# A change to a kernel

A Trainium2 kernel in raw Bass. Each change is traced through the code before it is run; then its result is given, and at the end why.

## The inputs

From the reference program:

~~~python
D_MODEL = 2048
BATCH = 1
SEQ = 512
DEPTH = 1
DEC_BATCH = 8
DEC_SEQ = 1
PAST_LEN = 4096
PAGE_SIZE = 128
D_MIX = D_MODEL
D_RET = D_MIX // 2
D_ATT = D_MIX - D_RET
HEAD_DIM = 128
N_RET_HEADS = D_RET // HEAD_DIM
N_ATT_HEADS = D_ATT // HEAD_DIM
N_KV_HEADS = 2
N_GROUP = N_ATT_HEADS // N_KV_HEADS
D_KV = N_KV_HEADS * HEAD_DIM
N_IDX_HEADS = 16
D_IDX = 128
TOPK_MAX = 256
RET_CHUNK = 128
Q_BLOCK = 128
ROPE_BASE = 10000.0
NORM_EPS = 1e-6
SPLITS = (D_RET, D_RET, D_RET, D_RET, D_ATT, D_KV, D_KV, D_ATT, N_IDX_HEADS * D_IDX, D_IDX, N_IDX_HEADS)
D_IN_PROJ = 4 * D_RET + 2 * D_ATT + 2 * D_KV + N_IDX_HEADS * D_IDX + D_IDX + N_IDX_HEADS
kernel_name = "hymba_retention_dsa_step"
_drawn_inputs = setup_inputs
def setup_inputs(seed: int = 0) -> dict:
    key = jax.random.key(seed)
    ks = jax.random.split(key, 12)
    n_pages = PAST_LEN // PAGE_SIZE
    n_used = DEC_BATCH * n_pages
    n_phys = n_used + (n_used + 3) // 4
    f32 = jnp.float32
    x_prompt = jax.random.normal(ks[0], (BATCH, SEQ, D_MODEL), f32)
    x_sample = jax.random.normal(ks[1], (DEC_BATCH, DEC_SEQ, D_MODEL), f32)
    cache_k = jax.random.normal(ks[2], (DEPTH, n_phys, PAGE_SIZE, N_KV_HEADS, HEAD_DIM), f32)
    cache_v = jax.random.normal(ks[3], (DEPTH, n_phys, PAGE_SIZE, N_KV_HEADS, HEAD_DIM), f32)
    cache_kidx = jax.random.normal(ks[4], (DEPTH, n_phys, PAGE_SIZE, D_IDX), f32)
    state_ret = jax.random.normal(ks[5], (DEPTH, DEC_BATCH, N_RET_HEADS, HEAD_DIM, HEAD_DIM), f32)
    page_table = jax.random.permutation(ks[6], n_phys)[:n_used].reshape(DEC_BATCH, n_pages).astype(jnp.int32)
    norm_g = 1.0 + 0.02 * jax.random.normal(ks[7], (DEPTH, D_MODEL), f32)
    w_in = jax.random.normal(ks[8], (DEPTH, D_MODEL, D_IN_PROJ), f32) * (D_MODEL ** -0.5)
    ret_norm_g = 1.0 + 0.02 * jax.random.normal(ks[9], (DEPTH, N_RET_HEADS, HEAD_DIM), f32)
    w_out = jax.random.normal(ks[10], (DEPTH, D_MIX, D_MODEL), f32) * (D_MIX ** -0.5)
    final_norm_g = 1.0 + 0.02 * jax.random.normal(ks[11], (D_MODEL,), f32)
    return {"x_prompt": x_prompt, "x_sample": x_sample, "cache_k": cache_k, "cache_v": cache_v,
            "cache_kidx": cache_kidx, "state_ret": state_ret, "page_table": page_table,
            "norm_g": norm_g, "w_in": w_in, "ret_norm_g": ret_norm_g, "w_out": w_out,
            "final_norm_g": final_norm_g}
def setup_inputs(seed=0):
    import zlib
    import numpy as np
    out = dict(_drawn_inputs(seed))
    spreads = {}
    factors = {}
    for name, (base, spread) in spreads.items():
        noise = np.random.default_rng([zlib.crc32(name.encode()), seed]).standard_normal(out[name].shape)
        drawn = base * np.exp(spread * noise) if base else spread * noise
        out[name] = __import__('jax').numpy.asarray(drawn.astype(out[name].dtype))
    for name, factor in factors.items():
        out[name] = (out[name] * factor).astype(out[name].dtype)
    return out
~~~

## The kernel

This version passes the check below. Parts that the changes do not touch are left out, as marked.

~~~python
import concourse.bass as bass
from concourse import mybir
from concourse.alu_op_type import AluOpType as ALU
from contextlib import ExitStack
F32 = mybir.dt.float32
F32R = mybir.dt.float32r
I32 = mybir.dt.int32
U32 = mybir.dt.uint32
ACT = mybir.ActivationFunctionType
AXX = mybir.AxisListType.X
P = 128
DM = 2048
T = 512
NS = 8
NT = T + NS
CUT = 2 * P
ARRIVAL = (0, 1, 4, 2, 3)
KT = DM // P
KC = KT // 2
NH = 8
NKV = 2
NG = NH // NKV
NIH = 16
# ... lines 24 to 27 left out
SELS = 256
# ... lines 29 to 31 left out
SCALE = P ** -0.5
NB_IN, NB = 35, 43
QT = T // P
SEG = {2: 0, 0: 384, 1: 512, 3: 768}
SEGW = 1280
LASTC = DM - 256
SEC = 4
SKEY = PAST // SEC
SPG = PAGES // SEC
# ... lines 41 to 46 stand in the diff
G3 = 72
def build(nc, x_prompt, x_sample, cache_k, cache_v, cache_kidx, state_ret, page_table, norm_g, w_in,
          ret_norm_g, w_out, final_norm_g, c_ident, c_rot, c_tri, c_bias, c_cols, c_eye,
          y_prompt, y_sample, nk_p, nv_p, nki_p, st_p, nk_s, nv_s, nki_s, st_s):
    ctx = ExitStack()
    with ctx:
        def sb(name, shape, dt=F32):
            return ctx.enter_context(nc.sbuf_tensor(name, shape, dt))
        def sem(name):
            return ctx.enter_context(nc.semaphore(name))
        Hh = sb("Hh", [P, KT, NT], F32R)
        Hl = sb("Hl", [P, KT, NT], F32R)
        Wraw = sb("Wraw", [P, 2, KC, 256])
        Wh = sb("Wh", [P, 2, KC, 256], F32R)
        Wl = sb("Wl", [P, 2, KC, 256], F32R)
        mix = sb("mix", [P, KT, NT])
        mix_at = nc.sbuf_base - 4 * KT * NT
        ident = sb("ident", [P, P])
# ... lines 65 to 78 left out
        st4 = sb("st4", [P, 64])
# ... lines 80 to 88 left out
        at = {}
        def place(name, shape, dt, off):
            n = 4
            for s in shape[1:]:
                n *= s
            off = (off + 31) // 32 * 32
            assert off + n <= room, (name, off, n, room)
            at[name] = (off, n)
            return nc.alloc_sbuf_tensor_at(name, shape, dt, offset=base + off), off + n
        XT, o = place("XT", [P, 5, DM], F32, 0)
        junk, o = place("junk", [P, DM], F32, o)
        gn, o = place("gn", [KT + NH, P], F32, o)
        ptb, o = place("ptb", [P, NS, PAGES], I32, o)
        scores, o = place("scores", [NS * SEC, SKEY + 4], F32, 0)
        cand, _ = place("cand", [NS, SEC * SELS], F32, 0)
        best, o = place("best", [NS * SEC, SELS], F32, o)
# ... lines 105 to 109 left out
        bm, o = place("bm", [P, SEGW], F32, persist)
        after_bm = o
        kiT, o = place("kiT", [P, NT], F32, o)
# ... lines 113 to 120 stand in the diff
        pidf, o3 = place("pidf", [P, NS, SEC], F32, o3)
# ... lines 122 to 132 stand in the diff
        kg, o = place("kg", [P, 4, 256], F32, 0)
        vg, o = place("vg", [P, 4, 256], F32, o)
        nkb, o = place("nkb", [P, 2, 2, 256], F32, o)
# ... lines 136 to 139 left out
        XS, _ = place("XS", [P, 2, NT], F32, o)
        vx, _ = place("vx", [G3, NS, P], F32R, o)
        XW, o = place("XW", [P, 2, NT], F32, o + 8 * NT)
        kq, o = place("kq", [P, 2, T], F32, o)
# ... lines 144 to 158 left out
        sidf, _ = place("sidf", [NS, SELS], F32, at["bterm"][0])
# ... lines 160 to 166 left out
        Ys, o = place("Ys", [NS, DM], F32, o)
        gfb, o = place("gfb", [P, DM], F32, o)
# ... lines 169 to 173 left out
        gb = nc.alloc_sbuf_tensor_at("gb", [P, DM], F32, offset=mix_at + 4 * KT * 288)
        grow = nc.alloc_sbuf_tensor_at("grow", [1, DM], F32, offset=mix_at + 4 * KT * 160)
        bank = [ctx.enter_context(nc.psum_tensor(f"bank{i}", [P, 512], F32)) for i in range(8)]
        def turned_tile(v, r):
            return bank[4 + v % 4][:, :].rearrange("p (k t) -> p k t", k=4)[:, :, 0:r]
        s_const = sem("s_const"); s_ident = sem("s_ident"); s_gin = sem("s_gin"); s_ptab = sem("s_ptab")
        x_in = [sem(f"x_in{i}") for i in range(5)]
        x_sq = sem("x_sq"); st4_set = sem("st4_set"); g_tr = sem("g_tr"); g_row = sem("gain_row_in"); ones_set = sem("ones_set"); g_mm = sem("gain_rows_mm"); x_norm = sem("x_norm"); x_tr = sem("x_tr")
        h_hi = sem("h_hi"); h_lo = sem("h_lo")
        w_in_sem = [sem("w_landed0"), sem("w_landed1")]
        w_hi = sem("w_hi"); w_lo = sem("w_lo"); a_used = sem("chunk_a_used")
        acc_done = sem("acc_done"); acc_free = sem("acc_free")
        dch = sem("dve_chain"); ach = sem("act_chain"); pch = sem("pool_chain")
        st_out = sem("stores_done"); kin_out = sem("index_keys_stored")
# ... lines 188 to 194 stand in the diff
        al_mm = sem("al_mm"); al_bias = sem("al_bias"); al_max = sem("al_max"); al_exp = sem("al_exp")
        p_ready = sem("p_ready"); at_tr = sem("at_tr"); at_ev = sem("at_ev"); av_mm = sem("av_mm"); av_mix = sem("av_mix")
        rot_done = sem("rot_done")
        kn_tr = sem("kn_tr"); kn_ev = sem("kn_ev"); sT_mm = sem("sT_mm"); am_ready = sem("am_ready")
        vn_tr = sem("vn_tr"); vs_tr = sem("vs_tr"); vn_ev = sem("vn_ev"); vx_ready = sem("vx_ready"); u_mm = sem("u_mm"); s_ready = sem("s_ready")
        us_mm = sem("us_mm"); sn_ready = sem("sn_ready"); sp_in = sem("sp_in"); ro_mm = sem("ro_mm"); ro_stat = sem("ro_stat")
        ro_nrm = sem("ro_nrm"); os_ev = sem("os_ev"); rn_tr = sem("rn_tr"); rn_mix = sem("rn_mix"); ros_mm = sem("ros_mm")
        st_s_out = sem("st_s_out"); st_p_out = sem("st_p_out")
        gs_tr = sem("gs_tr"); gs_n = sem("gs_n")
        l1_done = sem("l1_done"); bn_done = sem("bn_done"); brow_ready = sem("brow_ready"); cand_in = sem("cand_in"); tab_out = sem("tab_out")
        s_pti = sem("s_pti"); sel_f = sem("sel_f"); sel_tr = sem("sel_tr"); posu_ready = sem("posu_ready")
        rowf_in = sem("rowf_in"); row_ready = sem("row_ready"); nkb_in = [sem("new_keys_in"), sem("new_values_in")]
        kg_in = sem("kg_in"); vg_in = sem("vg_in")
        kg_fix = sem("kg_fix"); vg_fix = sem("vg_fix"); sk_tr = sem("sk_tr"); sk_ev = sem("sk_ev"); sl_mm = sem("sl_mm")
        sl_max = sem("sl_max"); sl_exp = sem("sl_exp"); sp_ready = sem("sp_ready"); spt_tr = sem("spt_tr"); spt_ev = sem("spt_ev")
        so_mm = sem("so_mm"); so_acc = sem("so_acc"); so_tr = sem("so_tr"); so_mix = sem("so_mix")
        pads_zero = sem("pads_zero"); kp_done = sem("k_pad_done"); vp_done = sem("v_pad_done"); qz_done = sem("q_windows_done"); vs_ev = sem("vs_ev"); m_hi = sem("m_hi"); ms_hi = sem("m_samples_hi"); ms_lo = sem("m_samples_lo"); m_lo = sem("m_lo_even"); m_lo2 = sem("m_lo_odd")
        y_res = sem("y_res"); y_tr = sem("y_tr"); y_add = sem("y_add"); y_sq = sem("y_sq"); y_gain = sem("y_gain"); y_rs = sem("y_rs")
        fin_act = sem("fin_act"); fin_dve = sem("fin_dve")
# ... lines 214 to 262 left out
        def _(sp):
# ... lines 264 to 316 left out
            for s in range(SEC):
                sp.dma_start(cand[:, SELS * s:SELS * s + SELS], best[NS * s:NS * s + NS, :]).then_inc(cand_in, 16)
# ... lines 319 to 359 left out
            sp.wait_ge(m_lo, KC)
            sp.wait_ge(m_lo2, KC)
            sp.dma_start(Y[:, :, :], x_prompt[0].rearrange("(t p) m -> p t m", p=P)).then_inc(y_res, 16)
            sp.dma_start(Ys[:, :], x_sample.rearrange("b o m -> (b o) m")).then_inc(y_res, 16)
            sp.dma_start(gfb[:, :], final_norm_g.partition_broadcast(P)).then_inc(y_res, 16)
            weight_loop(NB_IN + 2, NB)
            for i, by_act, by_dve in ((0, 1, 1), (1, 1, 3), (2, 2, 4), (3, 2, 6)):
                sp.wait_ge(fin_act, by_act)
# ... lines 368 to 373 stand in the diff
            sp.wait_ge(st_p_out, 16 * NH)
            sp.wait_ge(st_s_out, 16 * NH)
        @block.scalar
        def _(act):
# ... lines 378 to 382 left out
            def hi(n, a, step=None):
                v = step or Known(n - 1)
                act.wait_ge(w_in_sem[a], v(16, landed(n) - 16 * (n - 1)))
                if n == 0:
                    nc.scalar.activation(W0h[:, KC * a:KC * a + KC, 0:P + NIH], Wraw[:, a, :, 0:P + NIH],
                                         ACT.Copy).then_inc(w_hi, 1)
# ... lines 389 to 391 left out
                nc.scalar.activation(Wh[:, a, :, :], Wraw[:, a, :, :], ACT.Copy).then_inc(w_hi, 1)
            def index_queries(step):
                for t in range(2):
                    act.wait_ge(acc_done, step(4, 2 * t + 2))
                    nc.scalar.activation(mix[:, bass.ds(step(2, t - 2), 1), LATE],
                                         bank[2 * t][:, 0:NLATE].unsqueeze(1), ACT.Copy).then_inc(acc_free, 2)
            def output_columns(step):
                for i in range(4):
                    t, half = i // 2, i % 2
                    act.wait_ge(acc_done, step(4, i + 1))
                    if i == 0:
                        act.wait_ge(y_tr, step(3, -3 * NB_IN))
                    nc.scalar.activation(yT[:, t, part_tokens(half)], bank[i][:, 0:part_width(half)],
                                         ACT.Copy).then_inc(acc_free, 1)
            def evacuate(n, which=range(4)):
                if n == 0:
                    for i in range(2):
                        act.wait_ge(acc_done, i + 1)
                        nc.scalar.activation(kiT[:, part_tokens(i)], bank[i][:, 0:part_width(i)], ACT.Copy).then_inc(acc_free, 1)
                    act.wait_ge(acc_done, 4)
                    nc.scalar.activation(wiT[0:2 * NIH, LATE], bank[2][0:2 * NIH, 0:NLATE], ACT.Copy).then_inc(acc_free, 2)
                    return
                if indexing(n):
                    for t in range(2):
                        act.wait_ge(acc_done, 4 * n + 2 * t + 2)
                        nc.scalar.activation(mix[:, 2 * (n - 1) + t, LATE], bank[2 * t][:, 0:NLATE],
                                             ACT.Copy).then_inc(acc_free, 2)
                    return
                for place_ in which:
# ... lines 421 to 425 left out
                    act.wait_ge(acc_done, 4 * n + place_ + 1)
# ... lines 427 to 434 left out
                    elif n < NB_IN:
# ... lines 436 to 443 left out
                        elif t == 0:
                            if i == 0 and h:
                                act.wait_ge(vn_tr, h)
                            if half:
                                nc.scalar.activation(pads[:, 1, :].rearrange("p (g x) -> p g x", x=8)[:, 0:9:4, :],
                                                     bank[i][:, w - NS:w].unsqueeze(1).to_broadcast([P, 3, NS]),
                                                     ACT.Copy).then_inc(vp_done, 1)
# ... lines 451 to 458 left out
            def squares(i, c):
# ... lines 460 to 465 left out
                nc.scalar.activation(junk[0:r, :], XT[0:r, i, :], ACT.Square,
                                     accum_out=st4[0:r, c:c + 1]).then_inc(x_sq, 1)
            def high(pos, which=range(4)):
                i = ARRIVAL[pos]
                for g in which:
                    v = 4 * pos + g
                    act.wait_ge(x_tr, v + 1)
                    nc.scalar.activation(Hh[:, 4 * g:4 * g + 4, tok(i)], turned_tile(v, rows(i)),
                                         ACT.Copy).then_inc(h_hi, 1)
# ... lines 475 to 495 left out
            nc.scalar.activation(kin[:, 0:QT, :].rearrange("p t d -> p (t d)"), bank[4][:, :], ACT.Copy).then_inc(ki_ev, 1)
            act.wait_ge(ki_tr, 2)
            nc.scalar.activation(kin[0:NS, QT, :], bank[5][0:NS, 0:P], ACT.Copy).then_inc(ki_ev, 1)
            act.wait_ge(ki_tr, 3)
            nc.scalar.activation(wn[:, 1:QT, :], bank[6][:, NIH:NIH * QT].rearrange("p (t c) -> p t c", c=NIH),
                                 ACT.Copy, scale=NIH ** -0.5 * SCALE).then_inc(ki_ev, 1)
            act.wait_ge(ki_tr, 4)
            nc.scalar.activation(wn[0:NS, QT, :], bank[7][0:NS, 0:NIH], ACT.Copy,
                                 scale=NIH ** -0.5 * SCALE).then_inc(ki_ev, 1)
            act.wait_ge(ki_ev, 2)
            act.dma_start(nki_p[0, 0].rearrange("(t p) d -> p t d", p=P), kin[:, 0:QT, :]).then_inc(kin_out, 16)
            act.dma_start(nki_s[0].rearrange("b o d -> b (o d)"), kin[0:NS, QT, :]).then_inc(kin_out, 16)
# ... lines 508 to 524 left out
            nc.scalar.activation(wsel[:, :, :].rearrange("p g (s x) -> p g s x", s=SEC)[:, :, :, 0:NS],
                                 bank[0][:, 0:2 * NS].rearrange("p (g b) -> p g b", g=2).unsqueeze(2).to_broadcast([P, 2, SEC, NS]),
                                 ACT.Copy).then_inc(wsel_ready, 1)
            act.wait_ge(si_acc, n_si)
            def keys_out(u):
# ... lines 530 to 532 left out
                nc.scalar.activation(kT[:, u % 6, :], bank[3 + u % 3][:, :], ACT.Copy).then_inc(kt_ev, 1)
            def relu_group(G):
                act.wait_ge(kq_mm, G + 1)
                if G >= 2:
# ... lines 537 to 543 stand in the diff
                for u in range(4 * G + 4, 4 * G + 7):
                    if u < 64:
                        keys_out(u)
# ... lines 547 to 551 left out
            for half in range(2):
                nc.scalar.activation(scores[:, 0:SKEY].rearrange("b (p h q) -> b h q p", h=2, q=KPR // 2)[:, half],
                                     bank[half][32 * half:32 * half + NS * SEC, 0:T].rearrange("b (q p) -> b q p", q=KPR // 2),
                                     ACT.Copy).then_inc(sc_out, 1)
            nc.scalar.activation(scores[:, SKEY:SKEY + 1], bank[2][0:NS * SEC, 0:1], ACT.Identity,
                                 bias=cols[0:NS * SEC, 6, 0:1]).then_inc(sc_out, 1)
            for n in (9, 10):
                hi(n + 1, 0)
                if n == 9:
                    act.wait_ge(sc_out, 3)
                evacuate(n)
                hi(n + 1, 1)
            for m in range(4):
# ... lines 565 to 567 left out
                nc.scalar.activation(dst[:, 0:QT, c], bank[4 + m % 2][:, :].rearrange("p (t d) -> p t d", t=QT),
                                     ACT.Copy).then_inc(kv_ev, 1)
                act.wait_ge(kv_tr, 2 * m + 2)
                nc.scalar.activation(dst[0:NS, QT, c], bank[6 + m % 2][0:NS, 0:P], ACT.Copy).then_inc(kv_ev, 1)
            def exps(h):
                for j, t in enumerate((2, 0, 1, 3)):
                    act.wait_ge(al_max, 4 * h + j + 1)
                    r = pb[:, SEG[t]:SEG[t] + P * (t + 1)]
                    nc.scalar.activation(r, r, ACT.Exp, bias=st4[:, 8 + t:9 + t],
                                         accum_out=st4[:, 12 + t:13 + t]).then_inc(al_exp, 1)
            def turned(h):
                if h:
                    act.wait_ge(av_mm, h)
                for j, (a, w) in enumerate(((0, 512), (512, 256), (768, 512))):
                    act.wait_ge(at_tr, 3 * h + j + 1)
                    nc.scalar.activation(pT[:, a:a + w], bank[4 + j][:, 0:w], ACT.Copy).then_inc(at_ev, 1)
# ... lines 584 to 593 left out
            def normalise(h):
                for c in range(4):
                    act.wait_ge(ro_stat, 4 * h + 4)
                    nc.scalar.activation(nrm[:, c, :], bank[4][:, P * c:P * c + P], ACT.Identity,
                                         bias=st4[:, 24 + c:25 + c], scale=st4[:, 20 + c:21 + c]).then_inc(ro_nrm, 1)
            def mix_high(k):
                nc.scalar.activation(Hh[:, k, 0:T], mix[:, k, 0:T], ACT.Copy).then_inc(m_hi, 1)
            def samples_high(k0):
                nc.scalar.activation(Hh[:, k0:k0 + KC, T:NT], mix[:, k0:k0 + KC, T:NT], ACT.Copy).then_inc(ms_hi, 1)
            act.wait_ge(st_out, 64)
            for h in range(NH):
# ... lines 605 to 608 left out
                if 0 < h - HP <= 4:
                    for i in range(2):
                        act.wait_ge(sk_tr, 2 * (h - HP - 1) + i + 1)
                        nc.scalar.activation(skT[:, i, :], bank[7 - i][:, :], ACT.Copy).then_inc(sk_ev, 1)
# ... lines 613 to 618 left out
                if 0 < h - HP <= 4:
                    act.wait_ge(sl_max, h - HP)
                    nc.scalar.activation(sprob[:, :], sprob[:, :], ACT.Exp, bias=st4[:, 33:34],
                                         accum_out=st4[:, 34:35]).then_inc(sl_exp, 1)
                hi(n + 2, 0)
                act.wait_ge(kn_tr, 2 * h + 1)
                nc.scalar.activation(kn[:, :, :].rearrange("p c d -> p (c d)"), bank[4][:, :], ACT.Copy,
                                     scale=cols[:, 1, h:h + 1]).then_inc(kn_ev, 1)
                act.wait_ge(kn_tr, 2 * h + 2)
                nc.scalar.activation(kst[:, :], bank[5][0:G3, 0:P], ACT.Copy, scale=SCALE)
                nc.scalar.activation(raws[64:G3, :], bank[5][64:G3, 0:P], ACT.Copy, scale=SCALE).then_inc(kn_ev, 1)
# ... lines 630 to 643 left out
                nc.scalar.activation(raws[32:40, :], bank[5][32:40, 0:P], ACT.Copy).then_inc(vs_ev, 1)
                evacuate(n + 1, (3,))
                act.wait_ge(vn_tr, h + 1)
                nc.scalar.activation(vn[:, :, :].rearrange("p c d -> p (c d)"), bank[7][:, :], ACT.Copy).then_inc(vn_ev, 1)
# ... lines 648 to 659 left out
            def y_squares(k, which=range(5), step=None):
                v = step or Known(k + NB_IN + 1)
                c, k_ = bass.ds(v(256, -256 * (NB_IN + 1)), 256), v(1, -NB_IN - 1)
                for i in which:
                    r = rows(i)
                    act.wait_ge(y_add, v(3, i // 2 + 1 - 3 * (NB_IN + 1)))
                    nc.scalar.activation(mix[0:r, 4 + i, 0:256], Y[:, i, c] if i < QT else Ys[:, c], ACT.Square,
                                         accum_out=ysq[0:r, i, bass.ds(k_, 1)]).then_inc(y_sq, 1)
            def y_scale(i):
                act.wait_ge(y_rs, i // 2 + 1)
                act.wait_ge(y_gain, 7)
                nc.scalar.activation(Y[:, i, 0:LASTC], Y[:, i, 0:LASTC], ACT.Copy, scale=st4[:, 40 + i:41 + i]).then_inc(fin_act, 1)
# ... lines 672 to 674 left out
            act.wait_ge(m_lo, KC)
            act.wait_ge(m_lo2, KC)
            with act.Fori(NB_IN + 1, NB - 1) as n:
                m = NB_IN + 1
                step = Step(act, n, (16, landed(m + 1) - 16 * m), (1, 0), (4, 1), (4, 2), (4, 3), (4, 4), (3, -3 * NB_IN),
# ... lines 680 to 686 left out
            evacuate(NB - 1, (2,))
            y_squares(7, (0, 1))
            y_scale(0)
# ... lines 690 to 695 stand in the diff
                v = step or Known(n)
                pool.wait_ge(w_hi, v(2, a + 1))
                nc.gpsimd.tensor_tensor(Wl[:, a, :, :], Wraw[:, a, :, :], Wh[:, a, :, :].bitcast(F32),
# ... lines 699 to 705 left out
            for a in range(2):
                pool.wait_ge(w_hi, a + 1)
                k = slice(KC * a, KC * a + KC)
# ... lines 709 to 711 left out
            pool.wait_ge(x_norm, 5)
            lo_loop(1, 10)
            cpages = cache_kidx[0].rearrange("n (r q) d -> (n r) (q d)", q=KPR)
# ... lines 715 to 726 stand in the diff
            def new_keys(j):
                nc.gpsimd.dma_start(nkb[:, 0, :, :].rearrange("p b c -> p (b c)"),
                                    nk_s[0, 2 * j:2 * j + 2].rearrange("b o c d -> (b o c d)").partition_broadcast(P)
                                    ).then_inc(nkb_in[0], 16)
            def selected(buf, rows_of, j, landed_):
                for i in range(2):
                    for half in range(2):
                        m = half * NS + 2 * j + i
                        nc.gpsimd.indirect_dma_start(buf[:, 2 * i + half, :], None, rows_of, bass.IndirectOffsetOnAxis(
                            ap=rowu[:, m:m + 1], axis=0)).then_inc(landed_, 16)
            def candidate_rows(which):
                for m in which:
                    nc.gpsimd.indirect_dma_start(rowf[:, m:m + 1], None, row_table, bass.IndirectOffsetOnAxis(
                        ap=posu[:, m:m + 1], axis=0)).then_inc(rowf_in, 16)
            def rotary(h, t):
                pool.wait_ge(acc_free, 4 * (19 + 2 * h) + 2 * t + 2)
                nc.gpsimd.tensor_tensor(XS[:, t, :], XS[:, t, :], rot[:, 0, :], ALU.mult).then_inc(pch, 1)
                nc.gpsimd.tensor_tensor(XW[:, t, :], XW[:, t, :], rot[:, 1, :], ALU.mult).then_inc(pch, 1)
# ... lines 745 to 750 left out
                nc.gpsimd.tensor_tensor(kq[:, t, :], XS[:, t, 0:T], XW[:, t, 0:T], ALU.add).then_inc(rot_done, 1)
                if h == 0:
                    pool.wait_ge(pads_zero, 1)
                if t == 0:
                    nc.gpsimd.tensor_tensor(pads[:, 0, :].rearrange("p (g x) -> p g x", x=8)[:, 0:9:4, :],
                                            XS[:, 0, T:NT].unsqueeze(1).to_broadcast([P, 3, NS]),
                                            XW[:, 0, T:NT].unsqueeze(1).to_broadcast([P, 3, NS]), ALU.add).then_inc(kp_done, 1)
# ... lines 758 to 784 left out
            def mix_low(half):
                for i in range(KC * half, KC * half + KC, 2):
                    k = ktile(NB_IN, half, i % KC)
                    pool.wait_ge(m_hi, i + 1)
                    nc.gpsimd.tensor_tensor(Hl[:, k, 0:T], mix[:, k, 0:T], Hh[:, k, 0:T].bitcast(F32),
                                            ALU.subtract).then_inc(m_lo, 1)
            lo(35, 0)
            mix_low(0)
            lo(35, 1)
            mix_low(1)
            def gain(v):
# ... lines 796 to 802 stand in the diff
                step = Step(pool, n, (2, 1), (2, 2), (256, -256 * 37), (5, 5 - 5 * 37))
                lo(n, 0, step=step)
# ... lines 805 to 808 left out
        def _(dve):
# ... lines 810 to 835 left out
            def scale(i):
                r = rows(i)
                v_.scalar_tensor_tensor(XT[0:r, i, :], XT[0:r, i, :], st4[0:r, column(i):column(i) + 1], gb[0:r, :],
                                        ALU.mult, ALU.mult).then_inc(x_norm, 1)
# ... lines 840 to 847 left out
            v_.memset(st4[:, 2:3], 1.0).then_inc(st4_set, 1)
# ... lines 849 to 872 left out
            v_.tensor_scalar(pidx[:, :, :], pidf[:, :, :], float(RPP), cols[:, 5, 0:1], ALU.mult, ALU.add).then_inc(pidx_ready, 1)
# ... lines 874 to 880 left out
            v_.tensor_copy(QS[:, :].rearrange("p (b x) -> p b x", x=32)[:, :, 0:NIH],
                           mix[:, :, T:NT].rearrange("p h b -> p b h")).then_inc(qs_ready, 1)
# ... lines 883 to 952 left out
            def topk(m):
                for _ in range(m):
                    k = done[0]
                    done[0] += 1
                    if k < L1:
                        first_level(k)
                    elif k < L1 + ROWS:
                        candidate_rows(k - L1)
                    elif k < 2 * L1 + ROWS:
                        second_level(k - L1 - ROWS)
                    elif k == 2 * L1 + ROWS:
                        link(v_.tensor_copy(sidf[:, :], besti[0:NS, :]))
                        v_.tensor_scalar(sidf[:, :], sidf[:, :], cols[0:NS, 6, 1:2], None, ALU.add).then_inc(sel_f, 1)
            def logits(h):
# ... lines 967 to 976 left out
                for j, t in enumerate((2, 0, 1, 3)):
# ... lines 978 to 980 left out
                    v_.tensor_scalar(r, r, st4[:, 16 + t:17 + t], None, ALU.mult).then_inc(p_ready, 1)
            def gate(h):
                dve.wait_ge(av_mm, h + 1)
                dve.wait_ge(acc_free, 4 * (12 + 2 * (h // 2)) + 4)
                v_.tensor_tensor(mix[:, NH + h, 0:T], bank[7][:, :], mix[:, NH + h, 0:T], ALU.mult).then_inc(av_mix, 1)
# ... lines 986 to 1002 left out
            def stats(h):
# ... lines 1004 to 1016 left out
                v_.scalar_tensor_tensor(q(24), mv[:, :, 0], -1.0, q(20), ALU.mult, ALU.mult).then_inc(ro_stat, 4)
            def gated(h):
                dve.wait_ge(rn_tr, h + 1)
                v_.scalar_tensor_tensor(mix[:, h, 0:T], bank[6][:, :], gret[:, h:h + 1], mix[:, h, 0:T],
                                        ALU.mult, ALU.mult).then_inc(rn_mix, 1)
# ... lines 1022 to 1035 left out
            def sample_gate(c):
# ... lines 1037 to 1039 left out
                v_.tensor_tensor(r, o_, r, ALU.mult).then_inc(so_mix, 1)
# ... lines 1041 to 1050 left out
            def sample_softmax(j):
                dve.wait_ge(sl_mm, j + 1)
                link(v_.tensor_scalar(sprob[:, :], bank[7][:, 0:SELS], SCALE, None, ALU.mult))
                link(v_.tensor_reduce(st4[:, 33:34], sprob[:, :], AXX, ALU.max))
                v_.tensor_scalar(st4[:, 33:34], st4[:, 33:34], -1.0, None, ALU.mult).then_inc(sl_max, 1)
                dve.wait_ge(sl_exp, j + 1)
# ... lines 1057 to 1064 stand in the diff
            def samples_low(k0, n):
                dve.wait_ge(ms_hi, n)
                v_.tensor_tensor(Hl[:, k0:k0 + KC, T:NT], mix[:, k0:k0 + KC, T:NT], Hh[:, k0:k0 + KC, T:NT].bitcast(F32),
                                 ALU.subtract).then_inc(ms_lo, 1)
            for h in range(NH):
# ... lines 1070 to 1073 left out
                    dve.wait_ge(sel_tr, 1)
                    v_.tensor_copy(posu[:, :], bank[7][:, 0:2 * NS]).then_inc(posu_ready, 1)
                topk(4)
# ... lines 1077 to 1083 stand in the diff
                    topk(22)
                if h == NH - 1:
                    mix_low(0)
# ... lines 1087 to 1103 left out
                v_.tensor_tensor(vx[:, :, :], vst[:, :].bitcast(F32).unsqueeze(1).to_broadcast([G3, NS, P]),
                                 eye[:, :].unsqueeze(2).to_broadcast([G3, NS, P]), ALU.mult).then_inc(vx_ready, 1)
                dve.wait_ge(sT_mm, h + 1)
                v_.scalar_tensor_tensor(am[:, :, :], bank[6][:, :].rearrange("p (c i) -> p c i", c=4), cols[:, 0, h:h + 1],
                                        tri[:, :].unsqueeze(1).to_broadcast([P, 4, P]), ALU.mult, ALU.mult).then_inc(am_ready, 1)
# ... lines 1109 to 1112 left out
                for c in range(1, 4):
                    dve.wait_ge(s_ready, 4 * h + c)
                    v_.scalar_tensor_tensor(stt[:, c, :], stt[:, c - 1, :], cols[:, 4, h:h + 1],
                                            bank[4][:, P * c:P * c + P], ALU.mult, ALU.add).then_inc(s_ready, 1)
                dve.wait_ge(sp_in, 16 * (h + 1))
                for j in range(2):
                    dve.wait_ge(us_mm, 2 * h + j + 1)
                    r = sp_[:, 4 * j:4 * j + 4, :].rearrange("p b e -> p (b e)")
                    v_.scalar_tensor_tensor(r, r, float(1.0 - 2.0 ** (-5 - h)), bank[(5, 7)[j]][:, :],
                                            ALU.mult, ALU.add).then_inc(sn_ready, 1)
                topk(8 if h != HP - 1 else 6 * SELS)
# ... lines 1124 to 1128 left out
                    new_token(1, h - HP - 1)
                if 0 <= h - HP < 4:
                    new_token(0, h - HP)
# ... lines 1132 to 1137 stand in the diff
            dve.wait_ge(ro_nrm, 4 * NH)
            link(v_.tensor_scalar(st4[:, 28:29], mv[:, 0, 1:2], EPS, None, ALU.add))
            rsqrt(st4[:, 28:29])
# ... lines 1141 to 1153 stand in the diff
                c = bass.ds(v(256, 0), 256)
                for j in which:
                    dve.wait_ge(y_tr, v(3, j + 1))
# ... lines 1157 to 1159 left out
                    else:
                        ins = v_.tensor_tensor(Ys[:, c], Ys[:, c], bank[6][0:NS, 0:256], ALU.add)
                    ins.then_inc(y_add, 1)
            def y_rsqrt(a, b):
                s = st4[:, 40 + a:40 + b]
                link(v_.tensor_reduce(s, ysq[:, a:b, :], AXX, ALU.add))
                link(v_.tensor_scalar(s, s, 1.0 / DM, EPS, ALU.mult, ALU.add))
                rsqrt(s, y_rs)
            def last_block(i):
                r = Y[:, i, LASTC:DM]
                v_.scalar_tensor_tensor(r, r, st4[:, 40 + i:41 + i], gfb[:, LASTC:DM], ALU.mult, ALU.mult).then_inc(fin_dve, 1)
            def other_blocks(i):
                v_.tensor_scalar(Y[:, i, 0:LASTC], Y[:, i, 0:LASTC], st4[:, 40 + i:41 + i], None, ALU.mult).then_inc(fin_dve, 1)
# ... lines 1173 to 1180 left out
            dve.wait_ge(y_gain, 7)
            other_blocks(1)
            y_block(Known(7), (1, 2))
            dve.wait_ge(y_sq, 40)
            y_rsqrt(2, 5)
            dve.wait_ge(y_rs, 2)
# ... lines 1187 to 1193 stand in the diff
            def part(n, a, i, step=None):
                v = step or Known(n)
                t, half = i // 2, i % 2
# ... lines 1197 to 1200 left out
                for k in range(KC):
                    kk = ktile(n, a, k)
                    if n == NB_IN and i == 0:
                        pe.wait_ge(m_lo2 if k % 2 else m_lo, (KC * a + k) // 2 + 1)
                    if n == NB_IN and half == 1 and k == 0:
                        pe.wait_ge(ms_lo, a + 1)
                    wh, wl = Wh[:, a, k, tile_cols(t)], Wl[:, a, k, tile_cols(t)]
                    mm(bank[i][:, 0:w], wh, Hh[:, kk, s], start=(a == 0 and k == 0), stop=False)
                    mm(bank[i][:, 0:w], wh, Hl[:, kk, s], start=False, stop=False)
                    last = mm(bank[i][:, 0:w], wl, Hh[:, kk, s], start=False, stop=(a == 1 and k == KC - 1))
# ... lines 1211 to 1221 stand in the diff
            def turn(out, in_, k=P):
                return nc.tensor.transpose(out, in_, ident[0:k, 0:k])
            pe.wait_ge(g_row, 16)
# ... lines 1225 to 1230 stand in the diff
                r = rows(i)
                pe.wait_ge(x_norm, pos + 1)
                for g in range(4):
                    v = 4 * pos + g
                    if v >= 4:
                        pe.wait_ge(h_lo, v - 3)
                    for k in range(4):
                        c = P * (4 * g + k)
                        last = turn(bank[4 + v % 4][:, P * k:P * k + r], XT[0:r, i, c:c + P], r)
# ... lines 1240 to 1251 stand in the diff
                for k in range(KC * a, KC * a + KC):
                    wh = W0h[:, k, 0:P]
                    mm(out, wh, Hh[:, k, s], start=(k == 0), stop=False)
# ... lines 1255 to 1257 left out
            def index_weights(s):
                out = bank[2][0:2 * NIH, s.start - P:s.stop - P]
                for k in range(KT):
                    wi = W0h[:, k, P:P + 2 * NIH]
# ... lines 1262 to 1278 stand in the diff
            index_weights(slice(CUT, NT)).then_inc(acc_done, 2)
            chunk(1, 0)
            chunk(1, 1)
            for t in range(QT):
                last = turn(bank[4][:, P * t:P * t + P], kiT[:, tok(t)])
            last.then_inc(ki_tr, 1)
            turn(bank[5][0:NS, 0:P], kiT[:, T:NT]).then_inc(ki_tr, 1)
            for t in range(1, QT + 1):
                out = bank[6][:, NIH * t:NIH * t + NIH] if t < QT else bank[7][0:NS, 0:NIH]
                for g in range(2):
                    last = mm(out, wiT[0:2 * NIH, tok(t)], ident[0:2 * NIH, NIH * g:NIH * g + NIH], start=(g == 0), stop=(g == 1))
# ... lines 1290 to 1298 left out
            for t in range(1, QT):
                for h in range(NIH):
# ... lines 1301 to 1303 left out
                    mm(bank[4 + i % 4][:, 0:w], mix[:, h, tok(t)], kiT[:, 0:w], start=True, stop=True).then_inc(si_mm, 1)
                    i += 1
            pe.wait_ge(ws_ready, 1)
            for g in range(2):
                last = turn(bank[0][:, NS * g:NS * g + NS], wsT[:, g, :, :].rearrange("a b h -> a (b h)"), NS)
            last.then_inc(ws_tr, 1)
            pe.wait_ge(si_relu, i)
            pe.wait_ge(qs_ready, 1)
            qs = QS[:, :].rearrange("p (b m) -> p b m", b=NS)
# ... lines 1313 to 1324 stand in the diff
                if G >= 2:
                    pe.wait_ge(sc_relu, G - 1)
                for j in range(4):
                    last = mm(bank[6 + G % 2][32 * j:32 * j + 32, :], qs[:, 4 * (G // 2 % 2) + j, :], kT[:, (4 * G + j) % 6, :],
                              start=True, stop=True, tile_position=(0, 32 * j))
                last.then_inc(kq_mm, 1)
            def row_product(G):
# ... lines 1332 to 1334 left out
                mm(bank[half][32 * half:32 * half + NS * SEC, :], wsel[:, g, NS * SEC * s:NS * SEC * s + NS * SEC],
                   (wiT, relu2)[half][:, 0:T], start=(G < 2), stop=(G >= 14), tile_position=(0, 32 * half)).then_inc(sc_row, 1)
# ... lines 1337 to 1352 left out
            for g in range(2):
                for j in range(4):
                    b = 4 * g + j
                    last = mm(bank[6][32 * j:32 * j + 32, g:g + 1], qs[:, b, :], kiT[:, T + b:T + b + 1],
                              start=True, stop=True, tile_position=(0, 32 * j))
            last.then_inc(kq_mm, 1)
            pe.wait_ge(sc_relu, 17)
            for g in range(2):
# ... lines 1361 to 1367 stand in the diff
            pe.wait_ge(acc_free, 44)
            for m in range(4):
# ... lines 1370 to 1372 left out
                for t in range(QT):
                    last = turn(bank[4 + m % 2][:, P * t:P * t + P], src[:, tok(t)])
                last.then_inc(kv_tr, 1)
                turn(bank[6 + m % 2][0:NS, 0:P], src[:, T:NT]).then_inc(kv_tr, 1)
# ... lines 1377 to 1416 left out
            def outputs(h):
                pe.wait_ge(am_ready, h + 1)
                pe.wait_ge(s_ready, 4 * h + 4)
                for c in range(4):
                    o_ = bank[4][:, P * c:P * c + P]
                    last = mm(o_, am[:, c, :], vn[:, c, :], start=True, stop=(c == 0))
                    if c:
                        last = mm(o_, kq[:, 1, tok(c)], stt[:, c - 1, :], start=False, stop=True)
                last.then_inc(ro_mm, 1)
                pe.wait_ge(sn_ready, 2 * h + 2)
                pe.wait_ge(qz_done, h + 1)
                for r in range(2):
                    at_ = 31 - (2 * h + r)
                    for j in range(4):
                        last = mm(bank[5][32 * j:32 * j + 32, 0:P], QZ[:, 2 * j + r, at_:at_ + 32], sp_[:, 2 * j + r, :],
                                  start=(r == 0), stop=(r == 1), tile_position=(0, 32 * j))
                last.then_inc(ros_mm, 1)
# ... lines 1434 to 1463 left out
            def turn_outputs(h):
                pe.wait_ge(ro_nrm, 4 * h + 4)
                pe.wait_ge(am_ready, h + 1)
                if 0 <= h - HP < 4:
                    pe.wait_ge(sk_ev, 2 * (h - HP) + 2)
                for c in range(4):
                    last = turn(bank[6][:, P * c:P * c + P], nrm[:, c, :])
                last.then_inc(rn_tr, 1)
            for h in range(NH):
# ... lines 1473 to 1505 left out
                for c in range(4):
                    last = turn(bank[4][:, P * c:P * c + P], kq[:, 0, tok(c)])
                last.then_inc(kn_tr, 1)
                pe.wait_ge(kp_done, h + 1)
                turn(bank[5][0:G3, 0:P], pads[:, 0, :]).then_inc(kn_tr, 1)
                def turn_new_values():
# ... lines 1512 to 1518 stand in the diff
                if h == HP:
                    pe.wait_ge(posu_ready, 1)
                if 0 < h - HP <= 4:
                    pe.wait_ge(spt_ev, h - HP)
                if h == HP + 5:
                    pe.wait_ge(so_acc, 4)
                    pe.wait_ge(rn_mix, h)
                    turn(bank[6][:, 0:P], SVn[:, :]).then_inc(so_tr, 1)
                for c in range(4):
                    last = turn(bank[7][:, P * c:P * c + P], vT[:, tok(c)])
# ... lines 1529 to 1539 left out
                    last = mm(bank[4][:, P * c:P * c + P], kn[:, c, :], vn[:, c, :], start=True, stop=True)
                last.then_inc(u_mm, 1)
                pe.wait_ge(vx_ready, h + 1)
# ... lines 1543 to 1549 stand in the diff
                if k:
                    pe.wait_ge(y_add, v(3, -3 * (NB_IN + 1)))
                for j in which:
                    if j < 2:
                        for t in range(2):
                            for m in range(2):
                                last = turn(bank[4 + j][:, 256 * t + P * m:256 * t + P * m + P], yT[:, m, tok(2 * j + t)])
                    else:
# ... lines 1558 to 1564 stand in the diff
            chunk(NB_IN + 1, 0)
            turn_y(0)
            chunk(NB_IN + 1, 1)
            with pe.Fori(NB_IN + 2, NB - 1) as n:
                m = NB_IN + 2
                step = Step(pe, n, (2, 1), (2, 2), (4, -3), (4, -2), (4, -1), (4, 0), (3, -3 * (NB_IN + 1)))
                chunk(m, 0, step=step)
                turn_y(1, step=step)
                chunk(m, 1, step=step)
# ... lines 1574 to 1589 left out
    half = 64
# ... lines 1591 to 1639 left out
~~~

## The check

Each version is built for the chip and then run in the instruction-level simulator with its race detector on. The run must end, and the outputs must be finite and agree with the reference within bounds. A version can fail by a data race, a semaphore race, a deadlock, NaN or inf, wrong values, a read of memory that it has not written, or a refusal by the build. The simulator fills memory that was never written with NaN and refuses most reads of bytes that still belong to an earlier tile.

## Change 1, to the kernel above

~~~diff
--- before.py
+++ after.py
@@ -41,6 +41,7 @@
 KPR = SKEY // P
 RPP = P // KPR
 HP = 2
+NKX = 9
 NEWROW = float(1 << 22)
 LATE = slice(P, NT)
 NLATE = NT - P
@@ -113,8 +114,8 @@
         wiT, o = place("wiT", [P, NT], F32, o)
         wn, o = place("wn", [P, 5, NIH], F32, o)
         kin, _ = place("kin", [P, 5, P], F32, o)
-        kT, o3 = place("kT", [P, 6, T], F32, o)
-        QS, o3 = place("QS", [P, NS * 32], F32, o3)
+        kT = mix[:, 0:6, 0:T]
+        QS, o3 = place("QS", [P, NS * 32], F32, o + 3 * 4 * KPR * P)
         wsT, o3 = place("wsT", [NS, 2, 4, 32], F32, o3)
         wsel, o3 = place("wsel", [P, 2, SEC * (NS * SEC + NS)], F32, o3)
         pidx, o3 = place("pidx", [P, NS, SEC], U32, o3)
@@ -122,11 +123,11 @@
         relu2, o3 = place("relu2", [P, T], F32, o3)
         ptm, _ = place("ptm", [P, NS * SEC, SPG], F32, at["relu2"][0])
         kx = []
-        for i in range(6):
-            off = (at["scores"][0], at["best"][0])[i] if i < 2 else o3
+        for i in range(NKX):
+            off = (at["scores"][0], at["best"][0])[i] if i < 2 else o + 4 * KPR * P * (i - 2) if i < 5 else o3
             t_, o4 = place(f"kx{i}", [P, KPR * P], F32, off)
             kx.append(t_)
-            o3 = o4 if i >= 2 else o3
+            o3 = o4 if i >= 5 else o3
         assert at["kx1"][0] + 4 * KPR * P <= persist
         kaT, o = place("kaT", [P, NKV, NT], F32, after_bm)
         after_kaT = o
@@ -188,7 +189,7 @@
         ki_tr = sem("ki_tr"); ki_ev = sem("ki_ev")
         si_mm = sem("si_mm"); si_relu = sem("si_relu"); si_acc = sem("si_acc")
         ws_ready = sem("ws_ready"); ws_zero = sem("ws_zero"); ws_tr = sem("ws_tr"); wsel_ready = sem("wsel_ready"); qs_ready = sem("qs_ready")
-        pidx_ready = sem("pidx_ready"); kx_in = [sem(f"kx_in{i}") for i in range(6)]
+        pidx_ready = sem("pidx_ready"); kx_in = [sem(f"kx_in{i}") for i in range(NKX)]
         kx_tr = sem("kx_tr"); kt_ev = sem("kt_ev"); kq_mm = sem("kq_mm")
         sc_relu = sem("sc_relu"); sc_row = sem("sc_row"); sc_out = sem("sc_out"); bm_ready = sem("bm_ready")
         kv_tr = sem("kv_tr"); kv_ev = sem("kv_ev"); qb_ready = sem("qb_ready")
@@ -368,6 +369,7 @@
                 sp.wait_ge(fin_dve, by_dve)
                 store(y_prompt[0, P * i:P * i + P, :], Y[:, i, :])
             sp.wait_ge(fin_dve, 7)
+            sp.wait_ge(fin_act, 3)
             store(y_sample.rearrange("b o m -> (b o) m"), Ys[:, :])
             sp.wait_ge(st_out, stores[0])
             sp.wait_ge(kin_out, 32)
@@ -537,7 +539,6 @@
                     act.wait_ge(sc_row, G - 1)
                 w = T if G < 16 else 2
                 nc.scalar.activation((wiT, relu2)[G % 2][:, 0:w], bank[6 + G % 2][:, 0:w], ACT.Relu).then_inc(sc_relu, 1)
-            act.wait_ge(kin_out, 32)
             for u in range(4):
                 keys_out(u)
             for G in range(16):
@@ -690,6 +691,8 @@
             evacuate(NB - 1, (3,))
             y_squares(7, (2, 3, 4))
             y_scale(2)
+            nc.scalar.activation(Ys[:, LASTC // 2:LASTC], Ys[:, LASTC // 2:LASTC], ACT.Copy,
+                                 scale=st4[0:NS, 44:45]).then_inc(fin_act, 1)
         @block.gpsimd
         def _(pool):
             def lo(n, a, step=None):
@@ -715,12 +718,14 @@
             pool.wait_ge(pidx_ready, 1)
             for v in range(4 * 8):
                 s, b = v // NS, v % NS
-                if v >= 6:
-                    w = v - 6
+                if v == 2:
+                    pool.wait_ge(kin_out, 32)
+                if v >= NKX:
+                    w = v - NKX
                     pool.wait_ge(kx_tr, 8 * (w // 4) + 4 + w % 4 + 1)
                 nc.gpsimd.indirect_dma_start(
-                    kx[v % 6][:, :], None, cpages,
-                    bass.IndirectOffsetOnAxis(ap=pidx[:, b, s:s + 1], axis=0)).then_inc(kx_in[v % 6], 16)
+                    kx[v % NKX][:, :], None, cpages,
+                    bass.IndirectOffsetOnAxis(ap=pidx[:, b, s:s + 1], axis=0)).then_inc(kx_in[v % NKX], 16)
             lo_loop(10, 19)
             kr = cache_k[0].rearrange("n s c d -> (n s) (c d)")
             vr = cache_v[0].rearrange("n s c d -> (n s) (c d)")
@@ -796,7 +801,8 @@
                 c = bass.ds(v(256, -256 * 37), 256)
                 pool.wait_ge(y_sq, v(5, 5 - 5 * 37))
                 nc.gpsimd.tensor_tensor(Y[:, :, c], Y[:, :, c], gfb[:, c].unsqueeze(1).to_broadcast([P, QT, 256]),
-                                        ALU.mult).then_inc(y_gain, 1)
+                                        ALU.mult)
+                nc.gpsimd.tensor_tensor(Ys[:, c], Ys[:, c], gfb[0:NS, c], ALU.mult).then_inc(y_gain, 1)
             lo(36, 0)
             lo(36, 1)
             with pool.Fori(37, NB) as n:
@@ -1057,8 +1063,8 @@
                 link(v_.reciprocal(st4[:, 35:36], st4[:, 34:35]))
                 v_.tensor_scalar(sprob[:, :], sprob[:, :], st4[:, 35:36], cols[:, 6, 4 + j:5 + j],
                                  ALU.mult, ALU.mult).then_inc(sp_ready, 1)
-            def mix_low(half):
-                for i in range(KC * half + 1, KC * half + KC, 2):
+            def mix_low(half, which=range(4)):
+                for i in range(KC * half + 1 + 2 * which.start, KC * half + 1 + 2 * which.stop, 2):
                     k = ktile(NB_IN, half, i % KC)
                     dve.wait_ge(m_hi, i + 1)
                     v_.tensor_tensor(Hl[:, k, 0:T], mix[:, k, 0:T], Hh[:, k, 0:T].bitcast(F32), ALU.subtract).then_inc(m_lo2, 1)
@@ -1077,7 +1083,7 @@
                 if h:
                     gated(h - 1)
                 if h == 0:
-                    topk(14)
+                    topk(12)
                     gate(7)
                     topk(8)
                 else:
@@ -1132,6 +1138,7 @@
             stats(NH - 1)
             keep_states_out(NH - 1)
             samples_low(KC, 1)
+            mix_low(1, range(3))
             dve.wait_ge(os_ev, NH)
             link(v_.bn_stats(bnst[:, 0, :], OSn[:, :]))
             link(v_.bn_aggr(mv[:, 0, :], bnst[:, 0, :]))
@@ -1141,13 +1148,13 @@
             v_.tensor_scalar(OSn[:, :], OSn[:, :], mv[:, 0, 0:1], st4[:, 28:29],
                              ALU.subtract, ALU.mult).then_inc(gs_n, 1)
             gated(NH - 1)
+            mix_low(1, range(3, 4))
             dve.wait_ge(gs_tr, 1)
             link(v_.tensor_tensor(OSn[:, 0:64].rearrange("p (h j r) -> p j h r", h=NH, r=2),
                                   bank[7][:, 0:P].rearrange("p (j h r) -> p j h r", j=4, r=2)[:, :, 0:NH, :],
                                   gret[:, :].unsqueeze(1).unsqueeze(3).to_broadcast([P, 4, NH, 2]), ALU.mult))
             v_.tensor_tensor(mix[:, 0:NH, T:NT], OSn[:, 0:64].rearrange("p (h b) -> p h b", h=NH),
                              mix[:, 0:NH, T:NT], ALU.mult).then_inc(gs_n, 1)
-            mix_low(1)
             samples_low(0, 2)
             dve.wait_ge(y_res, 48)
             def y_block(v, which=range(3)):
@@ -1187,7 +1194,8 @@
             last_block(2)
             last_block(3)
             other_blocks(3)
-            v_.scalar_tensor_tensor(Ys[:, :], Ys[:, :], st4[0:NS, 44:45], gfb[0:NS, :], ALU.mult, ALU.mult).then_inc(fin_dve, 1)
+            v_.scalar_tensor_tensor(Ys[:, LASTC:DM], Ys[:, LASTC:DM], st4[0:NS, 44:45], gfb[0:NS, LASTC:DM], ALU.mult, ALU.mult)
+            v_.tensor_scalar(Ys[:, 0:LASTC // 2], Ys[:, 0:LASTC // 2], st4[0:NS, 44:45], None, ALU.mult).then_inc(fin_dve, 1)
         @block.tensor
         def _(pe):
             mm = nc.tensor.matmul
@@ -1211,11 +1219,11 @@
                 if a == 1:
                     last.then_inc(acc_done, 2 if indexing(n) else 1)
                 return last
-            def chunk(n, a, between=None, step=None, at_=2):
+            def chunk(n, a, between={}, step=None):
                 pe.wait_ge(w_lo, (step or Known(n))(2, a + 1))
                 for place_, i in enumerate((0, 2) if indexing(n) else banks(n)):
-                    if place_ == at_ and between:
-                        between()
+                    if place_ in between:
+                        between[place_]()
                     last = part(n, a, i, step)
                 if a == 0:
                     last.then_inc(a_used, 1)
@@ -1225,6 +1233,9 @@
             pe.wait_ge(ones_set, 1)
             for i in range(4):
                 mm(bank[i][:, :], ones[:, :], grow[:, 512 * i:512 * i + 512], start=True, stop=True).then_inc(g_mm, 1)
+            def keep_busy(times):
+                for _ in range(times):
+                    turn(bank[3][:, 0:P], ident[:, :])
             pe.wait_ge(s_ident, 16)
             def turn_tokens(pos):
                 i = ARRIVAL[pos]
@@ -1240,12 +1251,9 @@
                     last.then_inc(x_tr, 1)
             pe.wait_ge(s_gin, 32)
             turn(bank[7][:, 0:KT + NH], gn[:, :], KT + NH).then_inc(g_tr, 1)
-            pe.wait_ge(x_norm, 1)
+            keep_busy(24)
             turn_tokens(0)
             turn_tokens(1)
-            def keep_busy(times):
-                for _ in range(times):
-                    turn(bank[3][:, 0:P], ident[:, :])
             def index_keys(a, s):
                 half = s.start >= CUT
                 out = bank[half][:, s.start - CUT * half:s.stop - CUT * half]
@@ -1262,17 +1270,16 @@
                     mm(out, wi, Hh[:, k, s], start=(k == 0), stop=False)
                     last = mm(out, wi, Hl[:, k, s], start=False, stop=(k == KT - 1))
                 return last
-            keep_busy(24)
+            keep_busy(8)
             pe.wait_ge(h_lo, 8)
             pe.wait_ge(w_lo, 1)
             index_keys(0, slice(0, CUT))
             turn_tokens(2)
-            keep_busy(4)
+            turn_tokens(3)
             pe.wait_ge(w_lo, 2)
             index_keys(1, slice(0, CUT)).then_inc(acc_done, 1)
-            turn_tokens(3)
+            turn_tokens(4)
             index_weights(slice(P, CUT))
-            turn_tokens(4)
             pe.wait_ge(h_lo, 20)
             index_keys(0, slice(CUT, NT))
             index_keys(1, slice(CUT, NT)).then_inc(acc_done, 1)
@@ -1313,12 +1320,12 @@
             def turn_keys(u):
                 G, j = u // 4, u % 4
                 v, half = 4 * (G // 2) + j, G % 2
-                pe.wait_ge(kx_in[v % 6], 16 * (v // 6 + 1))
+                pe.wait_ge(kx_in[v % NKX], 16 * (v // NKX + 1))
                 if u >= 3:
                     pe.wait_ge(kt_ev, u - 2)
                 for q in range(KPR // 2):
                     c = P * (KPR // 2 * half + q)
-                    last = turn(bank[3 + u % 3][:, P * q:P * q + P], kx[v % 6][:, c:c + P])
+                    last = turn(bank[3 + u % 3][:, P * q:P * q + P], kx[v % NKX][:, c:c + P])
                 last.then_inc(kx_tr, 1)
             def products(G):
                 pe.wait_ge(kt_ev, 4 * G + 4)
@@ -1361,7 +1368,7 @@
                 last = mm(bank[2][0:NS * SEC, 0:1], wsel[:, g, NS * SEC * 3:NS * SEC * 4], wiT[:, g:g + 1],
                           start=(g == 0), stop=(g == 1))
             last.then_inc(sc_row, 1)
-            chunk(9, 0, lambda: pe.wait_ge(sc_out, 3), at_=1)
+            chunk(9, 0, {1: lambda: pe.wait_ge(sc_out, 3)})
             chunk(9, 1)
             chunk(10, 0)
             chunk(10, 1)
@@ -1512,7 +1519,7 @@
                     pe.wait_ge(kn_ev, 2 * h + 2)
                     pe.wait_ge(vp_done, h + 1)
                     turn(bank[5][0:G3, 0:P], pads[:, 1, :]).then_inc(vs_tr, 1)
-                chunk(n + 1, 1, turn_new_values, at_=3)
+                chunk(n + 1, 1, {3: turn_new_values})
                 pe.wait_ge(acc_free, 4 * (n + 1) + 2)
                 pe.wait_ge(kn_ev, 2 * h + 2)
                 pe.wait_ge(sn_ready, 2 * h) if h else pe.wait_ge(av_mix, NH)
@@ -1543,7 +1550,6 @@
                 for j in range(2):
                     mm(bank[(5, 7)[j]][:, :], kst[:, :], vx[:, 4 * j:4 * j + 4, :].rearrange("p b e -> p (b e)"),
                        start=True, stop=True).then_inc(us_mm, 1)
-            outputs(NH - 1)
             def turn_y(k, which=range(3), step=None):
                 v = step or Known(k + NB_IN + 1)
                 pe.wait_ge(acc_free, v(4, -2 if which == (0,) else 0))
@@ -1558,7 +1564,7 @@
                         for m in range(2):
                             last = turn(bank[6][0:NS, P * m:P * m + P], yT[:, m, T:NT])
                     last.then_inc(y_tr, 1)
-            chunk(NB_IN, 0, lambda: turn_outputs(NH - 1))
+            chunk(NB_IN, 0, {1: lambda: outputs(NH - 1), 3: lambda: turn_outputs(NH - 1)})
             pe.wait_ge(gs_n, 1)
             turn(bank[7][:, 0:P], OSn[:, :]).then_inc(gs_tr, 1)
             chunk(NB_IN, 1)
~~~

### Trace

1. The diff, in order.
   - `NKX = 9` is added, and `kT` becomes `mix[:, 0:6, 0:T]`. `QS` starts at `o + 3 * 4 * KPR * P`, and `kx2..kx4` take the old `kT` bytes.
   - `kx_in` grows to nine semaphores.
   - SP adds `fin_act` 3 before the `Ys` store. ACT drops its `kin_out` wait and gains a scale of `Ys[:, 896:1792]`.
   - Pool waits `kin_out` 32 at `v == 2` and uses modulo 9. `gain` also multiplies `Ys`, with one increment on the second instruction.
   - DVE: `mix_low` takes a range, `topk(14)` becomes 12, `mix_low(1)` is split and moved up, and the `Ys` finish is split.
   - PE: `between` becomes a dict. `keep_busy` is defined earlier and called before `turn_tokens(0)` in place of `pe.wait_ge(x_norm, 1)`, and the token turns are reordered.
   - `turn_keys` uses modulo 9. `outputs(NH - 1)` moves into `chunk(NB_IN, 0)` at place 1, and `turn_outputs` to place 3.

2. Space for `kx`. SKEY = 4096/4 = 1024 and KPR = 8, so one `kx` is 8*128*4 = 4096 bytes. The old `kT` was 6*512*4 = 12288 = 3*4096, so `kx2..kx4` fill it exactly and `QS` keeps its address. Four buffers follow at `o3`, as before (then `kx2..kx5`, now `kx5..kx8`). The footprint is unchanged.

3. Is `kin` overwritten by `kx2`? `kin` lies at `o` with 5*128*4 = 2560 bytes, inside `kx2`. Pool stops at `v == 2` with `pool.wait_ge(kin_out, 32)`, and both `kin` stores add 16 each. ACT issues those stores after `ki_ev` 2, without needing the key gathers. The new tenant waits for the last reader.

4. `kx` reuse. For v = 9, w = 0 and the wait is `kx_tr` 5: slot 0's second half is u = 4 (G = 1, j = 0), so the count is 5. For v = 20, w = 11: 8*2+4+3+1 = 24, and u = 23. For v = 31, w = 22: 8*5+4+2+1 = 47, and u = 46. On PE, `kx_in[v % NKX]` at 16*(v//9+1) gives 16 for v = 0..8 and 64 for v = 27..31. The counts agree.

5. Does `kT` in `mix` destroy index queries? Prompt queries sit in `mix[:, h, P:NT]`. ACT executes `act.wait_ge(si_acc, n_si)` before any `keys_out`, which follows the relus and hence the `si_mm` matmuls. `QS` copies only columns T:NT, which `kT` does not cover. The wait inside `keys_out` on slot reuse is left out, but its modulus 6 is unchanged.

6. `Ys`. Pool's gain waits `y_sq` 5(k+1), and square i = 4 waits for the block's third `y_add`, so sum and square precede the multiply. ACT's new scale follows `y_scale(2)`, which waits `y_rs` 2 and `y_gain` 7. The three column ranges 0:896, 896:1792 and 1792:2048 are disjoint and complete. `fin_act` reaches 3 from two `y_scale` calls and the new instruction. Operands are F32 in SBUF on partitions 0..7. The earlier instruction of each pair carries no increment; the Trainium skill's PSUM page describes these queues as strict FIFO, and the existing `kst`/`raws` pair on ACT relies on the later increment in the same way.

7. `mix_low`. Half 1 with `range(3)` gives i = 9, 11, 13, and `range(3, 4)` gives 15; the default for half 0 gives 1, 3, 5, 7. The union and the `m_lo2` order are unchanged. The early part follows `stats(NH - 1)`, which needs `outputs(NH - 1)`, issued on PE after chunk 34, so old `Hl` reads are past. ACT's placement of `mix_high` is left out.

8. `outputs(7)` at place 1. Place 0 must be bank 0, since only `i == 0` carries the `m_lo` waits, so it has `half` 0 and no `ms_lo` wait. It needs `m_lo2` up to 4, from `mix_low(0)` inside DVE's loop at h = 7 before `am_ready`. No cycle appears there. `topk(12)` loses two steps, which `topk(22)` at h = 1 absorbs.

9. The dict. `{1: ...}` for chunk 9 and `{3: turn_new_values}` reproduce the old places, and the default `{}` is never modified.

10. The start of PE's stream. The order is now: `pe.wait_ge(g_row, 16)`, `pe.wait_ge(ones_set, 1)`; four matmuls `mm(bank[i][:, :], ones[:, :], grow[...]).then_inc(g_mm, 1)` for i = 0..3; `s_ident` 16; `s_gin` 32; the turn of `gn` into bank 7; then `keep_busy(24)`. That helper does `turn(bank[3][:, 0:P], ident[:, :])`.
   Bank 3 at this moment holds gain columns 1536..2047, broadcast over 128 partitions by the fourth matmul. `scale` reads those gains from `gb`, an SBUF tensor, so an engine other than PE must copy bank 3 out after `g_mm`. The exact copying lines are left out, but the printed uses of `g_mm`, `gb` and `grow` leave no other purpose for these banks.

11. Does a wait hold `keep_busy` until that copy? `s_ident` and `s_gin` count loaded constants and gains; `g_row` and `ones_set` precede the matmuls. None follows a read of bank 3.
   In the old order `pe.wait_ge(x_norm, 1)` and both token turns came first. `x_norm` 1 is incremented by a `scale`, which has read the full `gb` row, so the copy was over. The retained `pe.wait_ge(x_norm, pos + 1)` inside `turn_tokens` now comes after the 24 transposes.

12. Consequence: transposes write bank 3, columns 0:128, on all four quadrants while another engine reads the same bank, or before it has read. The Trainium skill's PSUM page warns that TensorE writing and another engine reading one bank and quadrant collide, with no arbitration. An early transpose would also put identity values in `gb` columns 1536..1663.

13. The later `keep_busy(8)` follows two token turns, so it is behind `x_norm` 2 and bank 3 is free. The reordered turns keep their `h_lo` waits of v - 3.

14. Weighing: steps 2 to 9 show no definite fault on printed lines. The unordered bank 3 write of step 10 exists on every schedule and is met near the start, before any output. The expected first failure is a race on PSUM bank 3 between the PE warm-up transposes and the evacuation of the broadcast gain.

Verdict before the run: it fails with a data race (chance of passing: 5 in 100).

### Result

The version failed with a data race.

~~~text
PsumBankConflict: PSUM bank conflict (core 0): DVE READ(bank3) and the earlier PE WRITE(bank3) both use PSUM bank 3, partitions 0-31, and nothing orders them: the earlier instruction is PE instruction #23 and engine DVE is only synchronized with PE instructions through #4.
Prior Instruction I-4648 :  PE Matmult out=[dt.float32@bank3_set:[[512, 128], [1, 128]]] in=[dt.float32@ident_set:[[128, 128], [1, 128]], dt.float32@ident_set:[[128, 128], [1, 128]]] start_tensor_calc=True stop_tensor_calc=True is_transpose=True tile_size=(128, 128) tile_position=(0, 0) 
Current Instruction I-2516 : DVE TensorCopy wait:S[gain_rows_mm]>=4 out=[dt.float32@gb_118_set+1536:[[2048, 128], [1, 512]]] in=[dt.float32@bank3_set:[[512, 128], [1, 512]]]  update:S[dve_chain]++1
~~~

## Trying a fix

Steps 10 to 12 found this fault. PE instruction #23 is a `keep_busy(24)` transpose writing `bank3`; the DVE TensorCopy into `gb` from column 1536, after `gain_rows_mm` 4, still reads that bank, and DVE is synchronized with PE only through #4. The repair sends the early transposes to bank 4.

~~~diff
--- before.py
+++ after.py
@@ -1234,7 +1234,7 @@
             for i in range(4):
                 mm(bank[i][:, :], ones[:, :], grow[:, 512 * i:512 * i + 512], start=True, stop=True).then_inc(g_mm, 1)
-            def keep_busy(times):
+            def keep_busy(times, to=3):
                 for _ in range(times):
-                    turn(bank[3][:, 0:P], ident[:, :])
+                    turn(bank[to][:, 0:P], ident[:, :])
             pe.wait_ge(s_ident, 16)
             def turn_tokens(pos):
@@ -1252,5 +1252,5 @@
             pe.wait_ge(s_gin, 32)
             turn(bank[7][:, 0:KT + NH], gn[:, :], KT + NH).then_inc(g_tr, 1)
-            keep_busy(24)
+            keep_busy(24, 4)
             turn_tokens(0)
             turn_tokens(1)
~~~

Bank 4 holds neither gain rows nor `gn`, and its first printed reader follows `x_tr` 1, after `turn_tokens(0)` overwrites it in PE order. The `keep_busy(8)` call stays on bank 3 behind `x_norm` 2. No count or space total changes. The remaining risk is a fault hidden until now: the reordered token turns, the earlier `mix_low(1, range(3))`, or the moved `outputs(NH - 1)`, whose left-out partners on ACT cannot be checked. Passing is more likely than not. Chance of passing: 77 in 100.

The patched version passed the check.

The run confirms that bank 4 can take the first burst and that the patched version passes the simulator's check; it was not run on a chip. The patch cures the fault, adds no wait and gives up nothing of the change. `keep_busy(8)` needs no mending. The other hunks ran only together, so none is proven alone.

## Why change 1 failed

The rule is that a semaphore which releases the reader of a bank does not hold back the engine that fills it: `g_mm` at 4 lets the copy start and leaves PE free to write again. Before the change, `x_norm` 1 protected the bank, because the `scale` that raises it reads the whole row of `gb`.

The Trainium skill's PSUM page says that a TensorE write and a VectorE read in one bank and quadrant at the same time raise a collision and that the colliding read mostly gets wrong data, so on a chip the copy could be wrong where the two overlap in time. A transpose that lands before the copy reads its columns would instead leave identity values in `gb` columns 1536 to 1663.

The trace in hindsight. The trace's forecast was right. Steps 10 to 12 decided it, and they hold.

Step 10 inferred the copy from the uses of `g_mm` and `gb`, its lines being left out; the message confirms the copy and names DVE. Step 8 inferred bank 0 at place 0 with `banks` left out, and steps 5 and 7 rested partly on unprinted lines.

The patched version's pass covers the `kx`, `kT`, `Ys` and `mix_low` edits in the simulator only. Step 6 took completion order from a FIFO queue for the uncounted instructions of its pairs (Pool's multiply of `Y`, DVE's scale of `Ys[:, LASTC:DM]`). The page cited there states queue order, and a simulator pass does not settle the chip.

To carry over. When writes, even of values that nobody reads such as warm-up transposes, are moved ahead of a wait, check whether that wait implied that the bank they overwrite had been copied out, and whether anything else still orders them behind its reader.
